# A change to a kernel

A Trainium2 kernel in Tile. Each change is traced through the code before it is run; then its result is given, and at the end why.

## The inputs

From the reference program:

~~~python
D_MODEL = 1024
BATCH = 1
SEQ = 1024
DEPTH = 1
CHUNK = 64
Q_BLOCK = 128
MIX_WIDTH = D_MODEL
GLA_WIDTH = MIX_WIDTH // 2
DSA_WIDTH = MIX_WIDTH - GLA_WIDTH
GLA_HEADS = 4
GLA_DV = GLA_WIDTH // GLA_HEADS
GLA_DK = GLA_DV // 2
GLA_QK = GLA_HEADS * GLA_DK
GLA_LOWRANK = 16
GLA_TAU = 16.0
DSA_HEADS = 8
DSA_DH = DSA_WIDTH // DSA_HEADS
IDX_HEADS = 8
IDX_DIM = 64
TOPK_MAX = 256
D_FF = 2816
LN_EPS = 1e-5
RMS_EPS = 1e-6
DEEPNORM_ALPHA = (2.0 * DEPTH) ** 0.25
DEEPNORM_BETA = (8.0 * DEPTH) ** -0.25
IN_SPLITS = (GLA_QK, GLA_QK, GLA_WIDTH, GLA_WIDTH, GLA_LOWRANK,
             DSA_WIDTH, DSA_WIDTH, DSA_WIDTH, IDX_HEADS * IDX_DIM, IDX_DIM, IDX_HEADS)
IN_TOTAL = 2 * GLA_QK + 2 * GLA_WIDTH + GLA_LOWRANK + 3 * DSA_WIDTH + IDX_HEADS * IDX_DIM + IDX_DIM + IDX_HEADS
kernel_name = "hymba_gla_dsa_macaron_deepnorm"
_drawn_inputs = setup_inputs
def setup_inputs(seed: int = 0) -> dict:
    key = jax.random.key(seed)
    ks = jax.random.split(key, 17)
    nrm = lambda k, shape, fan_in, gain=1.0: jax.random.normal(k, shape, jnp.float32) * (gain * fan_in ** -0.5)
    return {
        "x": jax.random.normal(ks[0], (BATCH, SEQ, D_MODEL), jnp.float32),
        "w_in": nrm(ks[1], (DEPTH, D_MODEL, IN_TOTAL), D_MODEL),
        "w_gla_a2": nrm(ks[2], (DEPTH, GLA_LOWRANK, GLA_QK), GLA_LOWRANK),
        "b_gla_a": 0.1 * jax.random.normal(ks[3], (DEPTH, GLA_QK), jnp.float32),
        "gla_norm_g": 1.0 + 0.02 * jax.random.normal(ks[4], (DEPTH, GLA_DV), jnp.float32),
        "w_out": nrm(ks[5], (DEPTH, MIX_WIDTH, D_MODEL), MIX_WIDTH, DEEPNORM_BETA),
        "ffn1_w_gu": nrm(ks[6], (DEPTH, D_MODEL, 2 * D_FF), D_MODEL),
        "ffn1_w_down": nrm(ks[7], (DEPTH, D_FF, D_MODEL), D_FF, DEEPNORM_BETA),
        "ffn2_w_gu": nrm(ks[8], (DEPTH, D_MODEL, 2 * D_FF), D_MODEL),
        "ffn2_w_down": nrm(ks[9], (DEPTH, D_FF, D_MODEL), D_FF, DEEPNORM_BETA),
        "ln1_g": 1.0 + 0.02 * jax.random.normal(ks[10], (DEPTH, D_MODEL), jnp.float32),
        "ln1_b": 0.02 * jax.random.normal(ks[11], (DEPTH, D_MODEL), jnp.float32),
        "ln2_g": 1.0 + 0.02 * jax.random.normal(ks[12], (DEPTH, D_MODEL), jnp.float32),
        "ln2_b": 0.02 * jax.random.normal(ks[13], (DEPTH, D_MODEL), jnp.float32),
        "ln3_g": 1.0 + 0.02 * jax.random.normal(ks[14], (DEPTH, D_MODEL), jnp.float32),
        "ln3_b": 0.02 * jax.random.normal(ks[15], (DEPTH, D_MODEL), jnp.float32),
    }
def setup_inputs(seed=0):
    import zlib
    import numpy as np
    out = dict(_drawn_inputs(seed))
    spreads = {}
    factors = {'b_gla_a': 6.666,
     'gla_norm_g': 24.136,
     'ln2_g': 2.863,
     'ln2_b': 2.716,
     'ln3_g': 8.246,
     'ln3_b': 8.229}
    for name, (base, spread) in spreads.items():
        noise = np.random.default_rng([zlib.crc32(name.encode()), seed]).standard_normal(out[name].shape)
        drawn = base * np.exp(spread * noise) if base else spread * noise
        out[name] = __import__('jax').numpy.asarray(drawn.astype(out[name].dtype))
    for name, factor in factors.items():
        out[name] = (out[name] * factor).astype(out[name].dtype)
    return out
~~~

## The kernel

This version passes the check below. Parts that the changes do not touch are left out, as marked.

~~~python
from contextlib import ExitStack, contextmanager
import concourse.bass as bass
import concourse.tile as tile
from concourse import mybir
from concourse.masks import make_identity
F32 = mybir.dt.float32
F32R = mybir.dt.float32r
BF16 = mybir.dt.bfloat16
F16 = mybir.dt.float16
I32 = mybir.dt.int32
U8 = mybir.dt.uint8
AF = mybir.ActivationFunctionType
# ... lines 13 to 15 left out
P = 128
T = 1024
D = 1024
KD = D // P
FF = 2816
NF = FF // P
NB = T // P
# ... lines 23 to 54 left out
        raw = self.raw(f"raw{i}")
# ... lines 56 to 72 left out
        return pool.tile([P, 1024], F32, tag="raw", name=name, bufs=2)
    def pair(self, name):
        return [
            self.pool.tile([P, 1024], F32R, tag=t, name=f"{t}{name}", bufs=RING) for t in ("whi", "wlo")
# ... lines 77 to 81 left out
def v_cols(t):
    return t.rearrange("p (k f) -> p k f", k=KD)
# ... lines 84 to 89 left out
class Block:
    def __init__(self, ctx, tc, aps):
# ... lines 92 to 100 left out
        self.wpool = E(tc.tile_pool(name="wpool", bufs=1))
        self.ps_pj = E(tc.tile_pool(name="ps_pj", bufs=2, space=PSUM))
# ... lines 103 to 110 left out
        self.fill = []
# ... lines 112 to 114 left out
    def in_order(self, *engines):
        body = self.nc.cur_bb.bb.instructions
        last = body[-1]
        yield
        body = self.nc.cur_bb.bb.instructions
        start = next(k for k in reversed(range(len(body))) if body[k] is last) + 1
# ... lines 121 to 132 left out
    def any_order(self):
        last = self.nc.cur_bb.bb.instructions[-1]
        yield
        body = self.nc.cur_bb.bb.instructions
        start = next(k for k in reversed(range(len(body))) if body[k] is last) + 1
        self.loose.update(i.name for i in body[start:])
    def uid(self, s):
        self._ntile += 1
        return f"{s}_{self._ntile}"
    def new_half(self, slot, names=("xh", "xl"), shape=(P, KD, HT), dt=F32R):
# ... lines 143 to 145 left out
    def new_xT(self, slots=(0, 1)):
        halves = [self.new_half(i) for i in slots]
        return [[h[j] for h in halves] for j in range(2)]
    def split_T(self, src, b, xT, k0=0, k1=KD):
# ... lines 150 to 195 left out
    def two_sums(self, hl, first, second):
        for i, name in enumerate((first, second)):
            self.sums[name] = [t[:, 4 * i : 4 * i + 4, :] for t in hl]
    def turn_in(self, src, j, name):
        pt = self.ps_tp.tile([P, 4, P], F32, tag="tp", name=self.uid("tp"))
# ... lines 201 to 203 left out
    def feed(self, b, t):
        names = ("12", "22") if b >= NB // 2 else ("11", "21")
        for i, name in enumerate(names):
# ... lines 207 to 214 left out
    def plain_weights(self, r):
        out = {}
        for k, t in enumerate(r, 1):
# ... lines 218 to 222 left out
    def quad_weights(self, r, out):
        G = self.nc.gpsimd
        a11, a21, a12, a22 = [t[:, :, f * P : (f + 1) * P] for t in r for f in range(2)]
        for srcs in ((("A11", a11), ("A12", a12)), (("A22", a22),)):
            hl = [t.rearrange("p (s k f) -> p s k f", s=2, k=4) for t in self.w.pair(self.uid("q"))]
            for i, (name, src) in enumerate(srcs):
# ... lines 229 to 234 left out
        yield
        for names, t in ((("S4", "S1"), r[1]), (("S2", "S3"), r[0])):
            hl = [q.rearrange("p (k f) -> p k f", k=4) for q in self.w.pair(self.uid("q"))]
            for i, name in enumerate(names):
                out[name] = [q[:, :, i * P : (i + 1) * P] for q in hl]
            self.w.split(hl, t)
    def product(self, bank, left, right, start=True, stop=True):
# ... lines 242 to 244 left out
        for k in range(4):
# ... lines 246 to 249 left out
            while self.fill and self.fill[0][0] <= self.step:
                self.fill.pop(0)[1]()
# ... lines 252 to 255 left out
    def c_tile(self, cp, name):
        i = self.made_c % sum(n for _, n in cp)
# ... lines 258 to 260 left out
    def quad(self, a, weights, ps, cp):
# ... lines 262 to 267 left out
        def tile(name):
            return self.c_tile(cp, name)
# ... lines 270 to 273 left out
        yield
        for _ in weights:
            pass
# ... lines 277 to 287 left out
        yield c11, c12, c21, c22
    def gate_up(self, w_gu, first, fills, ps, cp, h_dram, w_down, t_dram):
        nc = self.nc
        V = nc.vector
        def fill(items):
            assert not self.fill
            self.step = 0
            self.fill = list(items)
        def quad(g, i):
            a = {}
            w = self.quad_weights(self.quad_raw(w_gu, i * FF + 2 * g * P), a)
            next(w)
            return self.quad(a, w, ps, cp)
        def store(g, h, spare):
# ... lines 302 to 308 left out
            for m, (name, _) in enumerate(self.DOWN):
# ... lines 310 to 312 left out
        fill(fills[0])
        h = {}
        for c in "12":
            for i, a in enumerate(first):
                banks = [self.bank(ps) for _ in range(2)]
# ... lines 318 to 326 left out
        fill(fills[1])
        begun = quad(1, 0)
        next(begun)
        assert not self.fill
        yield
        store(0, [h[f, c] for f in range(2) for c in "12"], [self.c_tile(cp, "s") for _ in range(3)])
# ... lines 333 to 360 left out
    def down(self, w_down, h_dram, t_dram, ps, load, after_block, after_all=None, ordered=None):
# ... lines 362 to 384 left out
        def add(bank, r, m, i):
# ... lines 386 to 388 left out
            for n, (left, right) in enumerate(((lh, wh), (lh, wl), (ll, wh))):
# ... lines 390 to 394 left out
        def stat(b, c):
            if b not in stats:
                stats[b] = self.small.tile([P, 2, 6], F32, tag="stats", name=self.uid("st"), bufs=NB)
# ... lines 398 to 441 left out
        for m, (name, _) in enumerate(self.DOWN):
            pools = ((self.ps_tp, "tp"), (self.ps_pj, "pj")) if m % 2 else ((ps, "z"), (ps, "y"))
            out = [pool.tile([P, 512], F32, tag=t, name=self.uid("pd"), bufs=2) for pool, t in pools for _ in range(2)]
# ... lines 445 to 467 left out
    def mixer_units(self, w_in, w_out):
# ... lines 469 to 481 left out
        def gla_units(p):
            u["gq", p] = add(v_cols, [(whole, cols(C_GQ + p * P))])
            u["gk", p] = add(v_cols, [(whole, cols(C_GK + p * P))])
# ... lines 485 to 527 left out
    def proj_feat(self, u, i, xT, m=P):
        return list(self.proj_steps(u, i, xT, m))[-1]
    def proj_steps(self, u, i, xT, m=P):
        nc = self.nc
        xh, xl = xT[0][i], xT[1][i]
        wh, wl = self.w.get(u)
        pt = self.ps_pj.tile([P, 512], F32, tag="pj", name=self.uid("pf"))
        for k in range(KD):
            nc.tensor.matmul(pt[:m], wh[:, k, :m], xh[:, k, :], start=(k == 0), stop=False)
            nc.tensor.matmul(pt[:m], wh[:, k, :m], xl[:, k, :], start=False, stop=False)
            nc.tensor.matmul(pt[:m], wl[:, k, :m], xh[:, k, :], start=False, stop=(k == KD - 1))
            yield pt
    def proj_tok(self, u, b, xT):
        return list(self.tok_steps(u, b, xT))[-1]
    def tok_steps(self, u, b, xT):
        nc = self.nc
        cols = slice((b % 4) * P, (b % 4) * P + P)
        xh, xl = xT[0][b // 4], xT[1][b // 4]
        pt = self.ps_pj.tile([P, 512], F32, tag="pj", name=self.uid("pt"))
        for k in range(KD):
            wh, wl = self.w.get(u + k // 2)
            nc.tensor.matmul(pt, xh[:, k, cols], wh[:, k % 2, :], start=(k == 0), stop=False)
            nc.tensor.matmul(pt, xh[:, k, cols], wl[:, k % 2, :], start=False, stop=False)
            nc.tensor.matmul(pt, xl[:, k, cols], wh[:, k % 2, :], start=False, stop=(k == KD - 1))
            yield pt
    def index_parts(self, u, xT, ip, mT, between, later):
# ... lines 554 to 558 left out
        for i in range(2):
# ... lines 560 to 569 left out
            next(between, None)
            for t in range(4):
# ... lines 572 to 578 left out
                next(between, None)
            for _ in between:
                pass
            if i == 0:
                yield
                between = later.pop()((ik_hi, ik_lo, iq))
        yield ik_hi, ik_lo, iq
# ... lines 586 to 594 left out
    def index_scores(self, b, parts, wI, ip, sp, ps, scores):
# ... lines 596 to 600 left out
        for c0 in range(0, n, w):
            for h in range(8):
# ... lines 603 to 614 left out
                if h == 3:
                    yield
            yield
        nc.gpsimd.memset(sc[0:64, n - 64 : n], NEG)
    def search_keys(self, scores, keep, sp, tp):
# ... lines 620 to 627 left out
        for gi, grp in enumerate(((2, 3, 4, 5), (6,), (7,))):
            s = {"blocks": grp, "act": gi >= 1, "id": gi, "n": (grp[-1] + 1) * P}
            t = keep.tile([P, 3, len(grp)], I32, name=f"search{gi}")
            s.update((k, t[:, j, :]) for j, k in enumerate(("ge", "thr", "cnt")))
            state.append(s)
        def count(s, value):
            count = s["cnt"].bitcast(F32)
            for j, b in enumerate(s["blocks"]):
# ... lines 636 to 662 left out
        for s in state:
            for j, b in enumerate(s["blocks"]):
# ... lines 665 to 674 left out
        above = self.small.tile([P, 1], F32, tag="mx", name=self.uid("above"))
# ... lines 676 to 724 left out
    def gla_pair(self, p, g, gp, go, sgp, ps, masks, consts, o_dram):
# ... lines 726 to 729 left out
        az = [gp.tile([P, HT], F32, tag="ee", name=self.uid("az"), bufs=2) for _ in range(2)]
# ... lines 731 to 757 left out
        yield
        gq, gk, gv, gg = g[p]
        states = [None]
        ebl = gp.tile([P, NB], F32, tag="ebl", name=self.uid("ebl"), bufs=2)
        nc.scalar.activation(ebl, bT.rearrange("p (b t) -> p b t", t=P)[:, :, P - 1], AF.Exp, scale=1.0 / 16)
        def turned_keys(i):
# ... lines 764 to 772 left out
            nc.gpsimd.tensor_mul(ke, gk[:, ts], el)
# ... lines 774 to 780 left out
        def states_of(i, kt):
            last = NB - 1 - 4 * i
            pkv = self.ps_tp.tile([P, 4, P], F32, tag="tp", name=self.uid("pkv"))
            for j in range(min(4, last)):
                for h in range(2):
                    rows = slice(h * 64, h * 64 + 64)
                    nc.tensor.matmul(
                        pkv[rows, j, :], kt[:, j, rows], gv[:, 4 * i + j, h * P : (h + 1) * P], start=True, stop=True
# ... lines 789 to 798 left out
        for i in range(2):
            ts = slice(i * HT, (i + 1) * HT)
            if not p:
                kt = turned_keys(i)
                yield
                states_of(i, kt)
                yield
            at = go.tile([P, 4, 2, P], F32, tag="at", name=self.uid("at"), bufs=1)
            for step, L in enumerate((0, 64, 32, 16, 8, 4, 2, 1)):
                if p and L == 4:
                    kt = turned_keys(i)
                if L == 8:
                    eb = gp.tile([P, HT], F32, tag="ee", name=self.uid("eb"), bufs=2)
                    nc.scalar.activation(eb, bT[:, ts], AF.Exp, scale=1.0 / 16)
                    V.tensor_mul(qe[0][:HP], gq[:HP, ts], eb[:HP])
                    nc.gpsimd.tensor_mul(qe[1][HP:], gq[HP:, ts], eb[HP:])
                if L == 0:
                    qk = kz[1]
                    nc.gpsimd.tensor_mul(qk, gk[:, ts], gq[:, ts])
# ... lines 818 to 827 left out
                    yield
# ... lines 829 to 837 left out
                kv, qv, ev, zv = [
                    t.rearrange("p (n s l) -> p n s l", s=2, l=L) for t in (gk[:, ts], gq[:, ts], ee, kk)
# ... lines 840 to 865 left out
                yield
            if p == 1 and i == 1:
                po = [self.ps_pj.tile([P, 4, P], F32, tag="pj", name=self.uid("po")) for _ in range(2)]
            else:
                po = [t.tile([P, 4, P], F32, tag="ps", name=self.uid("po")) for t in ps]
            for j in range(4):
                b = 4 * i + j
                tk = slice(j * P, (j + 1) * P)
                for h in range(2):
                    vcols = slice(h * P, (h + 1) * P)
                    nc.tensor.matmul(po[h][:, j, :], at[:, j, h, :], gv[:, b, vcols], start=True, stop=(b == 0))
# ... lines 877 to 879 left out
                if j % 2:
                    yield
            for h in range(2):
                ss = go.tile([P, 4], F32, tag="ss", name=self.uid("ss"), bufs=2)
                og = sgp.tile([P, 4, P], F32, tag=f"og{h}", name=self.uid("og"))
                sq = go.tile([P, P], BF16, tag="sq", name=self.uid("sq"), bufs=1)
# ... lines 886 to 888 left out
                rs = go.tile([P, 4], F32, tag="grs", name=self.uid("grs"), bufs=2)
                self.rsqrt(rs, ss, 4)
                for j in range(4):
                    V.scalar_tensor_tensor(
# ... lines 893 to 895 left out
                        gg[:, 4 * i + j, h * P : (h + 1) * P],
# ... lines 897 to 903 left out
                yield
# ... lines 905 to 916 left out
    def attend(self, kst, vt, bias, q_dram, qp, ep, tp, rp, ps, begin, end):
# ... lines 918 to 920 left out
        def logits(x):
            if x >= 8 * NB:
# ... lines 923 to 932 left out
            pl = ps.tile([P, 2, 512], F32, tag="lg", name=self.uid("lg"), bufs=2)
# ... lines 934 to 972 left out
                out[b] = self.ps_pj.tile([P, 4, P], F32, tag="pj", name=self.uid("pv"))
# ... lines 974 to 996 left out
        with self.in_order():
            for x in range(3):
                logits(x)
            for p in range(4 * NB):
                b, q = divmod(p, 4)
                if q == 0:
                    cat = begin(b)
                    if b + 1 < NB and b + 1 not in self.q_tiles:
# ... lines 1005 to 1014 left out
    def run(self):
# ... lines 1016 to 1022 left out
        q_dram, k_dram = [
            [[self.dram.tile([512, HT], F32, name=f"{t}_{s}{i}") for s in ("hi", "lo")] for i in range(2)]
# ... lines 1025 to 1027 left out
        with tc.tile_pool(name="masks", bufs=1, reuse_waits="tile") as mkp:
# ... lines 1029 to 1036 left out
        firsts, seconds = range(NB // 2), range(NB // 2, NB)
        def front(n, first, blocks, held, left, ps, early, fed):
# ... lines 1039 to 1041 left out
            def turned(j, name):
                src = {"T1": (j, 0), "T3": (j + 4, 0), "T2": (j + 4, 1), "T4": (j, 1)}
                src.update({"21": (j, 1), "12": (j + 4, 0), "22": (j + 4, 1)})
                def item():
# ... lines 1046 to 1050 left out
                    if (j, name) == (0, "T1"):
                        held.pop().close()
                        pool = left.enter_context(tc.tile_pool(name=f"t1_{n}", bufs=1, reuse_waits="tile"))
                        self.sums["T1"] = [pool.tile([P, 4, HT], F32R, name=f"t1{p}_{n}") for p in ("h", "l")]
# ... lines 1055 to 1059 left out
            def spread(at, gap, items):
                return [(at + int(gap * i), turned(*item)) for i, item in enumerate(items)]
# ... lines 1062 to 1076 left out
            next(work)
            return work
        def back(n, ps, src, norm, after_block, *more):
            kept, st = ExitStack(), ExitStack()
            pools = {
                t: x.enter_context(tc.tile_pool(name=f"{t}{n}", bufs=1, side="right", reuse_waits="tile"))
# ... lines 1083 to 1085 left out
            def load():
                acc = [pools["acc_a" if b < 4 else "acc_b"].tile([P, D], F32, name=f"acc{n}_{b}") for b in range(NB)]
                for b in range(NB):
                    nc.sync.dma_start(acc[b], src[b * P : (b + 1) * P, :])
                ln.extend(self.bcast_row(pools["ln"], a[f"{norm}_{t}"], f"{t}_bc") for t in ("g", "b"))
                return acc, [pools["u"].tile([P, HT], F32, name=f"u{n}_{r}") for r in range(4)]
# ... lines 1092 to 1096 left out
        def two_pools(name):
            held, tiles = [], {}
            for which, bs in (("first", firsts), ("second", seconds)):
                held.append(ExitStack())
                pool = held[-1].enter_context(tc.tile_pool(name=f"{name}_{which}", bufs=1, side="right", reuse_waits="tile"))
                tiles.update((b, pool.tile([P, D], F32, name=f"{name}{b}")) for b in bs)
            return held, tiles
        def half_pair(pool, name):
            return [pool.tile([P, KD, HT], F32R, name=f"{name}{p}") for p in ("h", "l")]
# ... lines 1106 to 1114 left out
        with ExitStack() as st:
            xp = st.enter_context(tc.tile_pool(name="sums1", bufs=1, reuse_waits="tile"))
            for names in (("11", "21"), ("22", "12"), ("T2", "T3")):
                self.two_sums(half_pair(xp, f"b{names[0]}_"), *names)
# ... lines 1119 to 1134 left out
            for _ in work:
                pass
        xp_stack = ExitStack()
        self.xpool = xp_stack.enter_context(tc.tile_pool(name="xpool", bufs=1, reuse_waits="tile"))
        x1T = self.new_xT()
# ... lines 1140 to 1143 left out
        rest, kept = back(1, ps_ff, x[0], "ln1", norm1, lambda b, k, acc: self.split_T(acc[b], b, x1T, k, k + 4), ordered)
        ff_stack.close()
        cat_stack = ExitStack()
        with ExitStack() as s2:
# ... lines 1148 to 1151 left out
            nc.gpsimd.memset(one, 1.0)
            for b in range(TOPK // P):
                nc.gpsimd.memset(bias[b], 0.0)
                nc.gpsimd.memset(bias[b][0:64, b * P + 64 : (b + 1) * P], DROP)
            with ExitStack() as s3:
                mp = s3.enter_context(tc.tile_pool(name="mix", bufs=1, reuse_waits="tile"))
                ps = [
                    s3.enter_context(tc.tile_pool(name=f"ps_mix{i}", bufs=2, space=PSUM, reuse_waits="tile"))
                    for i in range(2)
                ]
                mT = mp.tile([P, T], F32, name="mT")
                wa2 = mp.tile([P, 256], F32, name="wa2")
                nc.sync.dma_start(wa2[R_GA : R_GA + 16, :], a["w_gla_a2"][0])
                ba = mp.tile([P, 2], F32, name="ba")
                nc.sync.dma_start(ba, a["b_gla_a"][0].rearrange("(t p) -> p t", p=P))
                gn = mp.tile([P, P], F32, name="gn")
                nc.sync.dma_start(gn, a["gla_norm_g"].to_broadcast([P, P]))
                ones = mp.tile([P, 1], F32, name="onesf")
                nc.gpsimd.memset(ones, 1.0)
                s4 = ExitStack()
                ip = [s4.enter_context(tc.tile_pool(name="idx0", bufs=1, reuse_waits="tile"))]
                rest, acc = rest
                def turned():
                    for b in range(4, NB):
                        rest[b - 4]()
                        if b > 4:
                            self.split_T(acc[b - 1], b - 1, x1T)
                        yield
                    self.split_T(acc[b], b, x1T)
                scores, later = {}, []
                parts = self.index_parts(um, x1T, ip, mT, turned(), later)
                next(parts)
                kept.close()
                raw_stack.close()
                ip += [s4.enter_context(tc.tile_pool(name=f"idx{i}", bufs=1, reuse_waits="tile")) for i in (1, 2)]
                wI = ip[2].tile([P, NB, 8], F32, name="wI")
                def early(parts):
                    self.index_weights(mT, wI, 0)
                    for b in range(TOPK // P, 4):
                        yield from self.index_scores(b, parts, wI, ip[2], sp, ps, scores)
                later.append(early)
                parts = next(parts)
                ordered.close()
                gqk = s3.enter_context(tc.tile_pool(name="gqk", bufs=1, side="right", reuse_waits="tile"))
                sgp = s3.enter_context(tc.tile_pool(name="stage", bufs=2, side="right", reuse_waits="tile"))
                def stage_split(pt, dst, t, i):
                    part = [sgp.tile([P, 512], F32R, tag=f"og{j}", name=self.uid("part")) for j in range(2)]
                    nc.scalar.activation(part[0], pt, AF.Copy)
                    nc.vector.tensor_sub(part[1], pt, part[0])
                    for j in range(2):
                        nc.sync.dma_start(dst[i][j][t * P : (t + 1) * P, :], part[j].bitcast(F32))
                def dk_items():
                    for t, u in enumerate(um["dk"]):
                        self.w.need(u, u)
                        for i in range(2):
                            stage_split(self.proj_feat(u, i, x1T), k_dram, t, i)
                            yield
                tkp = s3.enter_context(tc.tile_pool(name="search", bufs=1, side="right", reuse_waits="tile"))
                with s4:
                    self.index_weights(mT, wI, 1)
                    side = dk_items()
                    for b in range(4, NB):
                        for _ in range(2):
                            next(side)
                        for _ in self.index_scores(b, parts, wI, ip[2], sp, ps, scores):
                            pass
                tp = s3.enter_context(tc.tile_pool(name="topk", bufs=1, reuse_waits="tile"))
                gp = s3.enter_context(tc.tile_pool(name="gla", bufs=1, reuse_waits="tile"))
                go = s3.enter_context(tc.tile_pool(name="gla_out", bufs=1, reuse_waits="tile"))
                qz = [gp.tile([P, HT // 2], F32, name=f"qz{j}") for j in range(2)]
                kz = [gp.tile([P, HT], F32, name=f"kz{j}") for j in range(2)]
                heads = gp.tile([P, 2], F32, name="heads")
                nc.gpsimd.memset(heads, 0.0)
                for h in range(2):
                    nc.gpsimd.memset(heads[h * 64 : h * 64 + 64, h : h + 1], 1.0)
                qe = [go.tile([P, HT], F32, name=f"qe{h}") for h in range(2)]
                for h in range(2):
                    nc.gpsimd.memset(qe[h][(1 - h) * HP : (2 - h) * HP], 0.0)
                consts = (mT, wa2, ba, ones, heads, kz, qz, qe)
                g_in = {}
# ... lines 1232 to 1257 stand in the diff
                    for b in range(NB):
                        st = sgp.tile([P, 512], F32, tag="og0", name=self.uid("stage"))
                        nc.scalar.activation(st, self.proj_tok(u, b, x1T), AF.Copy)
                        nc.sync.dma_start(dv_dram[b // 4][b % 4 * P : (b % 4 + 1) * P, :], st)
                        yield
# ... lines 1263 to 1271 stand in the diff
                    pass
                self.interleave(dv_items(), gla(0), 3)
                items = gla_items(1)
                for _ in range(4):
                    next(items)
                side = gla(1)
                next(side)
                def fill():
                    yield from items
                    self.w.need(um["dq"][0], um["dq"][3])
# ... lines 1282 to 1296 stand in the diff
                        b, scores[b], found[b], one, lambda: tp.tile([P, T], F32, tag="work", name=self.uid("keep"), bufs=1)
                    )
            vp0 = cat_stack.enter_context(tc.tile_pool(name="att_v0", bufs=1, side="right", reuse_waits="tile"))
            catp = cat_stack.enter_context(tc.tile_pool(name="cat", bufs=4, side="right", reuse_waits="tile"))
            q0, e0, e1, tp, q1, e2, vp, rp = [
                s2.enter_context(tc.tile_pool(name=n, bufs=1, reuse_waits="tile"))
                for n in ("att_q0", "att_e0", "att_e1", "att_t", "att_q1", "att_e2", "att_v1", "att_r")
            ]
            kst = self.new_half(0, shape=(P, 4, T))
            ep = (e0, e1, e2)
            qp = []
            for i, pool in enumerate((q0, q1)):
                qq = pool.tile([P, 8, P], F32R, name=f"qq{i}")
                ql = pool.tile([P, 2, 4, P], F32R, name=f"ql{i}")
                for e in range(2):
                    nc.gpsimd.memset(ql[64 - e * 64 : 128 - e * 64, e, :, :].bitcast(F32), 0.0)
                qp.append((qq, ql))
                self.load_q(i, q_dram, qp[i])
            vt = [p.tile([P, 4, 512], F32, name=f"vt{i}") for i, p in enumerate((vp0, vp))]
            def load_keys(i):
                cs = slice(i * HT, (i + 1) * HT)
                for e in range(2):
                    for j in range(2):
                        r0 = 64 * (e ^ j)
                        src = k_dram[i][j].rearrange("(q e d) t -> e d q t", e=2, d=64)
                        nc.sync.dma_start(kst[e][r0 : r0 + 64, :, cs].bitcast(F32), src[e])
                nc.sync.dma_start(vt[i], dv_dram[i].rearrange("(b t) f -> t b f", t=P))
            load_keys(0)
            c0 = self.new_half(1)
            cat = []
            with tc.tile_pool(name="ps_att", bufs=1, space=PSUM, reuse_waits="tile") as ps:
                def begin(b):
                    c = catp.tile([P, D], F32, tag="cat", name=self.uid("cat"))
                    cat.append(c)
                    nc.sync.dma_start(c[:, 0:512], og_dram[b * P : (b + 1) * P, :])
                    if b == 1:
                        load_keys(1)
                    return c
                def end(b, c):
                    if b < 4:
                        self.split_cat(c, b, [[c0[0]], [c0[1]]])
                    if 0 < b < 5:
                        if b == 1:
                            self.w.need(um["out"][0], um["out"][0] + 3)
                        half = x1_dram[(b - 1) * P : b * P, 0:512]
                        xh = scores[NB - 1][:, 512:]
                        nc.sync.dma_start(xh, half)
                        pt = self.proj_tok(um["out"][0], b - 1, [[c0[0]], [c0[1]]])
                        nc.vector.scalar_tensor_tensor(xh, xh, ALPHA, pt, ALU.mult, ALU.add)
                        nc.sync.dma_start(half, xh)
                self.attend(kst, vt, bias, q_dram, qp, ep, tp, rp, ps, begin, end)
        with ExitStack() as st, ExitStack() as ff_stack:
            xp = st.enter_context(tc.tile_pool(name="sums2", bufs=1, reuse_waits="tile"))
            ln_stack = ExitStack()
            lp = ln_stack.enter_context(tc.tile_pool(name="ln2", bufs=1, reuse_waits="tile"))
            g_bc = self.bcast_row(lp, a["ln2_g"], "g_bc")
            b_bc = self.bcast_row(lp, a["ln2_b"], "b_bc")
            c1 = self.new_half(0)
            catT = [[c0[j], c1[j]] for j in range(2)]
            u = um["out"][0]
            self.w.need(u, u + 3)
            for b in range(4, NB):
                self.split_cat(cat[b], b, catT)
                half = x1_dram[b * P : (b + 1) * P, 0:512]
                xh = lp.tile([P, 512], F32, tag="xh", name=self.uid("x1h"), bufs=2)
                nc.sync.dma_start(xh, half)
                pt = self.proj_tok(u, b, catT)
                nc.vector.scalar_tensor_tensor(xh, xh, ALPHA, pt, ALU.mult, ALU.add)
                nc.sync.dma_start(half, xh)
            cat_stack.close()
            raw_stack = more_raw(2)
            held, acc = two_pools("x2_")
            for b in range(NB):
                nc.sync.dma_start(acc[b], x1_dram[b * P : (b + 1) * P, :])
            u = um["out"][1]
            self.w.need(u, u + 3)
            raw = [self.quad_raw(a["ffn2_w_gu"][0], c) for c in (0, FF)]
            first = [self.plain_weights(raw[0])]
            self.two_sums(half_pair(xp, "b2_"), "11", "21")
            self.turn = 0
# ... lines 1377 to 1379 left out
            for b in range(NB):
# ... lines 1381 to 1393 left out
            for _ in work:
                pass
# ... lines 1396 to 1404 left out
    def interleave(self, main, side, n, rest=True):
        for _ in main:
            for _ in range(n):
                next(side, None)
        if rest:
            for _ in side:
                pass
# ... lines 1412 to 1449 left out
~~~

## The check

Each version is built for the chip and then run in the instruction-level simulator with its race detector on. The run must end, and the outputs must be finite and agree with the reference within bounds. A version can fail by a data race, a semaphore race, a deadlock, NaN or inf, wrong values, a read of memory that it has not written, or a refusal by the build. The simulator fills memory that was never written with NaN and refuses most reads of bytes that still belong to an earlier tile. Tile gives a tile its slot at its first write; tiles of one tag take their slots in the order in which the code first writes them, while other ready work may be reordered; a deadlock over slots is found when the kernel is built.

## Change 1, to the kernel above

~~~diff
--- before.py
+++ after.py
@@ -1232,26 +1232,30 @@
                 def gla_items(p):
                     gq = gqk.tile([P, T], F32, tag="gq", name=f"gq{p}", bufs=1)
                     gk = gqk.tile([P, T], F32, tag="gk", name=f"gk{p}", bufs=1)
+                    gv = go.tile([P, NB, 256], F32, tag="gv", name=f"gv{p}", bufs=1)
+                    gg = go.tile([P, NB, 256], F32, tag="gg", name=f"gg{p}", bufs=1)
+                    g_in[p] = (gq, gk, gv, gg)
                     for dst, u, sc in ((gq, um["gq", p], 0.125), (gk, um["gk", p], 1.0)):
                         self.w.need(u, u)
                         for i in range(2):
                             pt = self.proj_feat(u, i, x1T)
                             nc.scalar.activation(dst[:, i * HT : (i + 1) * HT], pt, AF.Copy, scale=sc)
                             yield
-                    gv = go.tile([P, NB, 256], F32, tag="gv", name=f"gv{p}", bufs=1)
-                    gg = go.tile([P, NB, 256], F32, tag="gg", name=f"gg{p}", bufs=1)
-                    g_in[p] = (gq, gk, gv, gg)
                     u = um["gvg", p]
                     self.w.need(u, u + 3)
                     for b in range(NB):
-                        for pt in self.tok_steps(u, b, x1T):
-                            yield
+                        for k, pt in enumerate(self.tok_steps(u, b, x1T)):
+                            if k < KD - 1:
+                                yield
                         nc.scalar.activation(gv[:, b, :], pt[:, 0:256], AF.Copy)
                         nc.scalar.activation(gg[:, b, :], pt[:, 256:512], AF.Copy)
+                        if b < NB - 1:
+                            yield
                     nc.scalar.activation(gg, gg, AF.Silu)
                     for b in range(0, NB, 2):
                         gv2 = gg[:, b : b + 2, :].rearrange("p b (h f) -> p (b h) f", h=2)
                         (nc.vector if p else nc.gpsimd).tensor_mul(gv2, gv2, gn.unsqueeze(1).to_broadcast([P, 4, P]))
+                    yield
                 def dv_items():
                     u = um["dv"]
                     self.w.need(u, u + 3)
@@ -1263,9 +1267,11 @@
                 def dq_steps():
                     for i in range(2):
                         for t, u in enumerate(um["dq"]):
-                            for pt in self.proj_steps(u, i, x1T):
-                                yield
+                            for k, pt in enumerate(self.proj_steps(u, i, x1T)):
+                                if k < KD - 1:
+                                    yield
                             stage_split(pt, q_dram, t, i)
+                            yield
                 def gla(p):
                     return self.gla_pair(p, g_in, gp, go, sgp, ps, masks, consts, og_dram)
                 for _ in gla_items(0):
@@ -1282,15 +1288,14 @@
                     yield from dq_steps()
                 fill = fill()
                 with self.in_order():
-                    next(fill)
-                    for n in (7,) * 8 + (8, 0, 0, 0) + (6,) * 8:
+                    for n in (7,) * 8 + (8, 0, 0, 0) + (7,) * 8:
                         next(side)
                         for _ in range(n):
                             next(fill)
-                    for _ in fill:
-                        pass
                     for _ in side:
                         pass
+                for _ in fill:
+                    pass
                 found = self.search_keys(scores, bp, tkp, tp)
                 for b in scores:
                     bias[b] = self.keep_keys(
~~~

### Trace

1. Hunks in order.
 - `gla_items`: the `tile()` calls for `gv` and `gg` (pool `go`, tags "gv" and "gg", bufs=1) and `g_in[p] = ...` move above the gq/gk loop.
 - `gla_items`: the `tok_steps` loop yields only for k < 7. The two copies follow, then a yield if b < 7. A yield is added after the Silu and the gn multiplies.
 - `dq_steps`: yields only for k < 7, then `stage_split`, then a yield. Touches tag "pj" in `ps_pj` (2 slots), tags og0/og1 in `sgp` (2 slots each) and `q_dram`.
 - Driver: the leading `next(fill)` is gone. The last eight counts go from 6 to 7. `side` is drained before `fill`, and the rest of `fill` runs after the `in_order` block.

2. `g_in` and the moved `tile()` calls. `items = gla_items(1)` is advanced four times, and its first advance now sets `g_in[1]`. `next(side)` before the block runs `gla_pair` to its first bare `yield`; `gq, gk, gv, gg = g[p]` comes after that, in the first `next(side)` of the loop. In the old code the leading `next(fill)` set the entry. Does its removal leave a missing key? No: the entry is written four advances earlier, under the same key p=1.
 Do `gv1` and `gg1` displace tile 0? `gla_items(1)` is created after `interleave(dv_items(), gla(0), 3)`, which drains gla(0) because `rest=True`. A tile takes its slot at first write, and the first write to gv1 is the copy for b=0, which follows the last gla(0) reader in the code.

3. Generator shape. For k=7 the body does not yield; the `for` asks `tok_steps` for another value, the generator ends, and `pt` is still the last tile. Its last matmul has `stop=(k == KD - 1)`, so the copies read a finished sum. `proj_steps` behaves the same way.

4. Yield counts after the four advances. `items`: blocks 0 to 6 give 7 + 1 = 8 each, and block 7 gives 7 plus the final one, 8. That is 64. `dq_steps`: 2 halves × 4 units × (7 + 1) = 64, with four units because `um["dq"][0]` to `[3]` cover a width of 512. `fill` therefore has 128 yields.
 The loop asks for 56 + 8 + 0 + 56 = 120. Can a bare `next(fill)` raise StopIteration? No, 8 yields remain. The `next(side)` calls number 8 + 4 + 8 = 20 before and after, and the side generator's own code is untouched, so that count holds.

5. When is gv block b written? On fill advance 8(b+1): block 0 at 8, block 3 at 32, block 6 at 56, block 7 at 64. The old code wrote it on advance 8b+9, with one extra advance made up front, so both shift by one together.
 Readers in gla(1), half i=0: with `(0, 64, 32, 16, 8, 4, 2, 1)` and one yield per L, `next(side)` number s+1 runs step s after 7s fill advances. The keys for p=1 are built at L=4, step 5, after 35 advances. The call to `states_of` for p=1 is in lines left out, but it needs `kt`, so it comes no earlier than that. It reads gv blocks 0 to 3 (`min(4, 7)`), and block 3 was written at advance 32 ≤ 35. The margin is three advances, and the old figure was 36 against 33, the same margin.
 Step 0 reads `gk[:, ts]` and `gq[:, ts]`, both written by the four early advances.

6. The `po` loop for i=0. The eight L steps use nexts 1 to 8. Next 9 runs j=0,1 and reads gv blocks 0 and 1, after 56 advances. The 8 advances that follow reach 64: block 7, `AF.Silu` over all of `gg`, and the four multiplies. Next 10 runs j=2,3. Nexts 11 and 12 run the two h passes and read `gg[:, 0..3]`. Is the gate already through Silu there? Yes, advance 64 is in trip 9 and these reads are in trips 11 and 12. Had the extra yield been missing from the last block's 64th advance, the count would have slipped; the final `yield` sits after the multiplies, so advance 64 includes them.

7. Half i=1. Nexts 13 to 20 are its eight L steps, each followed by 7 advances. `states_of(1, ...)` reads blocks 4 to 6 (`last = 3`), all written by advance 56. The drain reads gv 4 to 7 and gg 4 to 7, complete at 64.

8. PSUM slots at the hand-over. For p=1, i=1, `po` takes two "pj" tiles, which is every slot of `ps_pj`. Is a projection open at that moment? A half-done unit would hold one slot while `po` needs both, and its remaining matmuls would come later in order. Of the 120 advances, 120 − 64 = 56 = 7 × 8 went to dq, so seven units are complete and the seventh one's `stage_split` has been issued. The order of tag "pj" is unit 7, po0, po1, unit 8. Both earlier projection tiles have all their readers before po0, and unit 8 waits only for po readers that stand before it. No cycle forms. At trips 10 to 12 the count is 64, also a unit boundary.
 Banks: each pj tile is [P,512] fp32, 2048 bytes, one full bank, so a `start=True` in another tile clears no bits of it; the Trainium skill gives the cleared region as the output's bank on the written quadrants.

9. Stage slots. In `sgp` the order is unit 7 parts, then og0 for h=0 and og1 for h=1 of i=1, then unit 8 parts. Each is 512 four-byte elements and each tag has two slots. Every earlier user's store precedes the later write in the code, so the waits all point backward.

10. The last dq unit outside `in_order` (t=3, i=1, 24 matmuls, a copy, a subtract, two DMAs). Which ordering is lost? The engine order imposed by the block; its body is in lines left out. Data dependencies remain: the matmuls wait for the pj slot, `stage_split` waits for the sum, and the DMAs wait for both parts. `q_dram` is read by `load_q`, later in the code, and is made of pool tiles, so the read is tracked as a dependency.
 Half 1 of `x1T` is read by this unit; `c0 = self.new_half(1)` is later and writes only after those reads. Weights: `self.w.need(um["dq"][0], um["dq"][3])` ran at advance 65, and no other printed `need` stands before unit 8. The next is `um["out"][0]` in `end(1)`, after the unit in code.
 Could the loosened unit produce a slot cycle? The next pj users are the attention tiles, which come after it in tag order, and unit 8 depends on nothing after itself.

11. The later weight request. Advance 65 used to fall in trip 9 and now falls in trip 13, after the h passes of i=0. Any splits it issues wait for gvg readers already issued, so the dependence still runs backward. The internals of `need` are not printed, so nothing more rests on them.

12. Weighing. No printed line produces a missing write, an open accumulation at the hand-over or a forward wait. The riskiest new place is the drain of `side` taking both pj slots with `fill` unfinished; 56 = 7 × 8 together with `stage_split` before the yield closes it. The next is `states_of(0)` reading gv block 3, closed by 35 ≥ 32. The remaining doubt is how the scheduler places the unit outside `in_order`. The forecast is a pass.

Verdict before the run: it passes the check (chance of passing: 87 in 100).

### Result

The version passed the check.

## Why change 1 passed

A near version deadlocked:

~~~text
DeadlockException: Deadlock detected!
Tile po_1080_8755 (needed by I-8757, InstMatmult from kernel.py::876) is waiting for a slot of tag 'pj' of pool 'ps_pj' (bufs=2); all of that tag's slots are held by pf_1075_8711, po_1079_8754.
Tile lg_1325_9627 (needed by I-9628, InstMatmult from kernel.py::937) is waiting for a slot of tag 'lg' of pool 'ps_att' (bufs=2); all of that tag's slots are held by lg_1317_9609, lg_1321_9618.
Tile rw_1829_11670 (needed by I-11671, InstDMACopy from kernel.py::212) is waiting for a slot of tag 'raw' of pool 'wpool' (bufs=2); all of that tag's slots are held by raw34_9961, raw36_11662.
[cut]
~~~

From that version to this one (the hunks that bear on the fault; 2 others are left out):

~~~diff
--- before.py
+++ after.py
@@ -1264,7 +1268,9 @@
                     for i in range(2):
                         for t, u in enumerate(um["dq"]):
-                            for pt in self.proj_steps(u, i, x1T):
-                                yield
+                            for k, pt in enumerate(self.proj_steps(u, i, x1T)):
+                                if k < KD - 1:
+                                    yield
                             stage_split(pt, q_dram, t, i)
+                            yield
                 def gla(p):
                     return self.gla_pair(p, g_in, gp, go, sgp, ps, masks, consts, og_dram)
@@ -1283,6 +1289,5 @@
                 fill = fill()
                 with self.in_order():
-                    next(fill)
-                    for n in (7,) * 8 + (8, 0, 0, 0) + (7,) * 7 + (6,):
+                    for n in (7,) * 8 + (8, 0, 0, 0) + (7,) * 8:
                         next(side)
                         for _ in range(n):
~~~

The place most likely to break is the drain of `side`. For `p == 1 and i == 1`, `po` takes two "pj" tiles, and `ps_pj` has `bufs=2`, so no projection may still hold a slot there.

The loop makes 56 + 8 + 56 = 120 advances. The first 64 finish `items`; the other 56 are seven dq units of eight. In `dq_steps` the eighth advance of a unit now runs `stage_split(pt, q_dram, t, i)` before its `yield`, so unit seven's last reader is already issued.

The near version also made 1 + 56 + 8 + 49 + 6 = 120 advances. Its old generator yielded straight after the eighth k step, so unit seven's matmuls were done but its `stage_split` was left for the rest of `fill`, behind `side`. The message shows this: `po_1080_8755` waits for "pj", whose slots are held by `pf_1075_8711` and `po_1079_8754`. The split likely could not move ahead, because its `part` tiles share tags og0 and og1 with the `og` tiles before them in the code, and those follow from `po`.

Two rules decide it: a tile's slot is released only after all its accesses, and, by the check's text, tiles of a tag are first written in code order. The earlier passing kernel was protected by draining `fill` before `side`.

On a chip. No chip run of this version is shown, and a pass in the simulator leaves that open.

The trace in hindsight. The forecast was right. Step 8 decided it: 120 − 64 = 56 = 7 × 8, with the split issued before the yield. The near run adds that a unit with no matmul left can still block, if its reader is missing. Step 9 rested on stores of `og` in left-out lines, step 5 on the unprinted call of `states_of` for p=1, and steps 10 and 11 on the unprinted bodies of `in_order` and `need`. The pass settles, for this build and the simulator, the doubt over the dq unit left outside `in_order`.

To carry over. When a generator that fills PSUM tiles is interleaved with code that takes every slot of the same tag, count the advances to the hand-over and check that the last tile's reader, and not only its last matmul, is issued before that point.
